# A change to a kernel

A Trainium2 kernel in raw Bass. Each change is traced through the code before it is run; then its result is given, and at the end why.

## The inputs

From the reference program:

~~~python
D_MODEL = 1024
BATCH = 1
SEQ = 1024
DEPTH = 1
DEC_BATCH = 1
DEC_SEQ = 256
PAST_LEN = 128
GRID_W = 64
WIN_H = 8
WIN_W = 16
NA_HEADS = 8
NA_HEAD_DIM = 64
D_NA = NA_HEADS * NA_HEAD_DIM
RWKV_HEADS = 8
RWKV_HEAD_DIM = 64
D_RWKV = RWKV_HEADS * RWKV_HEAD_DIM
DECAY_LORA = 64
ICLR_LORA = 64
GATE_LORA = 128
N_DIR = 2
D_FF = 4 * D_MODEL
N_BRANCH = 2
D_SHIFT = 3 * D_RWKV + N_DIR * DECAY_LORA + N_DIR * ICLR_LORA + GATE_LORA
D_IN = 3 * D_NA + D_SHIFT + N_BRANCH * D_MODEL
RMS_EPS = 1e-6
GN_EPS = 64e-5
kernel_name = 'hybrid_natten_rwkv7_encoder'
_drawn_inputs = setup_inputs
def setup_inputs(seed: int = 0) -> dict:
    key = jax.random.key(seed)
    ks = jax.random.split(key, 32)
    f32 = jnp.float32
    def nrm(k, shape, scale):
        return jax.random.normal(k, shape, f32) * scale
    return {
        'x_prompt': nrm(ks[0], (BATCH, SEQ, D_MODEL), 1.0),
        'x_sample': nrm(ks[1], (DEC_BATCH, DEC_SEQ, D_MODEL), 1.0),
        'w_in': nrm(ks[2], (DEPTH, D_MODEL, D_IN), D_MODEL ** -0.5),
        'b_gate': nrm(ks[3], (DEPTH, N_BRANCH * D_MODEL), 0.1),
        'rpb': nrm(ks[4], (DEPTH, NA_HEADS, 2 * WIN_H - 1, 2 * WIN_W - 1), 0.1),
        'mu_prev': jax.random.uniform(ks[5], (DEPTH, D_SHIFT), f32, 0.0, 0.5),
        'mu_next': jax.random.uniform(ks[6], (DEPTH, D_SHIFT), f32, 0.0, 0.5),
        'w0': jax.random.uniform(ks[7], (DEPTH, N_DIR, D_RWKV), f32, -6.0, -0.5),
        'w2': nrm(ks[8], (DEPTH, N_DIR, DECAY_LORA, D_RWKV), 0.1),
        'a0': nrm(ks[9], (DEPTH, N_DIR, D_RWKV), 0.1),
        'a2': nrm(ks[10], (DEPTH, N_DIR, ICLR_LORA, D_RWKV), 0.1),
        'g2': nrm(ks[11], (DEPTH, GATE_LORA, D_RWKV), GATE_LORA ** -0.5),
        'k_k': 0.85 + nrm(ks[12], (DEPTH, D_RWKV), 0.02),
        'k_a': 1.0 + nrm(ks[13], (DEPTH, D_RWKV), 0.02),
        'r_k': nrm(ks[14], (DEPTH, RWKV_HEADS, RWKV_HEAD_DIM), 0.1),
        'ln_w': 1.0 + nrm(ks[15], (DEPTH, D_RWKV), 0.02),
        'ln_b': nrm(ks[16], (DEPTH, D_RWKV), 0.02),
        'w_proj_a': nrm(ks[17], (DEPTH, D_NA, D_MODEL), D_NA ** -0.5),
        'w_proj_b': nrm(ks[18], (DEPTH, D_RWKV, D_MODEL), D_RWKV ** -0.5),
        'w_out': nrm(ks[19], (DEPTH, D_MODEL, D_MODEL), D_MODEL ** -0.5),
        'w_up': nrm(ks[20], (DEPTH, D_MODEL, D_FF), D_MODEL ** -0.5),
        'w_down': nrm(ks[21], (DEPTH, D_FF, D_MODEL), D_FF ** -0.5),
        'norm_pre_mix': 1.0 + nrm(ks[22], (DEPTH, D_MODEL), 0.02),
        'norm_post_mix': 1.0 + nrm(ks[23], (DEPTH, D_MODEL), 0.02),
        'norm_pre_ffn': 1.0 + nrm(ks[24], (DEPTH, D_MODEL), 0.02),
        'norm_post_ffn': 1.0 + nrm(ks[25], (DEPTH, D_MODEL), 0.02),
    }
def setup_inputs(seed=0):
    import zlib
    import numpy as np
    out = dict(_drawn_inputs(seed))
    spreads = {}
    factors = {'k_k': 10.674,
     'k_a': 3.349,
     'ln_w': 11.079,
     'ln_b': 12.224,
     'norm_post_mix': 10.631,
     'norm_pre_ffn': 39.087,
     'norm_post_ffn': 58.468,
     'rpb': 6.24}
    for name, (base, spread) in spreads.items():
        noise = np.random.default_rng([zlib.crc32(name.encode()), seed]).standard_normal(out[name].shape)
        drawn = base * np.exp(spread * noise) if base else spread * noise
        out[name] = __import__('jax').numpy.asarray(drawn.astype(out[name].dtype))
    for name, factor in factors.items():
        out[name] = (out[name] * factor).astype(out[name].dtype)
    return out
~~~

## The kernel

This version passes the check below. Parts that the changes do not touch are left out, as marked.

~~~python
import concourse.bass as bass
from concourse import mybir
from contextlib import ExitStack
import math
F32, F32R = mybir.dt.float32, mybir.dt.float32r
ACT = mybir.ActivationFunctionType
ALU = mybir.AluOpType
AX = mybir.AxisListType
P = 128
D = 1024
KD = D // P
TP, TS = 1024, 256
T = TP + TS
NT = T // P
GROUPS = ((0, 512), (512, 512), (1024, 256))
NG = len(GROUPS)
GRID_W = 64
WIN_H, WIN_W = 8, 16
HD = 64
CT = 4
D_SH = 1920
E_SH = D_SH // P
# ... lines 23 to 26 left out
NC = T // C
NC_P = TP // C
BT = 256
NB = T // BT
NB_P = TP // BT
GR = BT // C
STEPS = CT * NB
# ... lines 34 to 39 stand in the diff
NEG = -1e30
PM_MUP, PM_MUN, PM_BG, PM_G1, PM_G2 = 0, 15, 30, 46, 54
PM_RK = 62
NPC = 9
PM_EPS = PM_RK + CT * NPC
PM_ZERO = PM_EPS + 3
PM_N = PM_ZERO + 1
(W0A, W0B, A0A, A0B, K_K, K_A, R_K, LN_W, LN_B, K_1A) = range(10)
CN_ID, CN_ONES, CN_MEAN = 0, 128, 256
CN_HEADS, CN_ROWS = 384, 416
CN_N = 544
# ... lines 51 to 59 left out
def split_tiles(ctx, nc, name, shape):
    return [ctx.enter_context(nc.sbuf_tensor(f"{name}{part}", shape, mybir.dt.float32r))[
        tuple(slice(None) for _ in shape)] for part in ("h", "l")]
class Steps:
    def __init__(self, eng, sem, base=0):
        self.eng, self.sem, self.base, self.n = eng, sem, base, 0
# ... lines 66 to 70 left out
def products(nc, out, stationary, moving, first, last):
    pairs = ((0, 0), (0, 1), (1, 0))
    for n, (a, b) in enumerate(pairs):
        mm = nc.tensor.matmul(out, stationary[a], moving[b], start=first and n == 0,
                              stop=last and n == len(pairs) - 1)
    return mm
def zero_like(ap, zero):
    for _ in range(len(ap.shape) - 2):
        zero = zero.unsqueeze(1)
    return zero.to_broadcast(list(ap.shape))
def placed(nc, name, offset, shape, kind=F32):
    return nc.alloc_sbuf_tensor_at(name, shape, kind, offset=offset)[tuple(slice(None) for _ in shape)]
def carve(nc, regions):
    left = [list(r) for r in regions]
    def place(name, shape):
        size = -(-4 * math.prod(shape[1:]) // 32) * 32
        spot = next(r for r in left if r[1] - r[0] >= size)
# ... lines 88 to 94 stand in the diff
        def sem(n):
            sems.append(nc.alloc_semaphore("sc_" + n))
            return sems[-1]
# ... lines 98 to 101 left out
        joins = cs[:, CS_L:CS_L + LEVELS * 2 * C].rearrange("p (l t) -> p l t", l=LEVELS)
# ... lines 103 to 106 left out
        placed = slice(0, 32 * NG)
# ... lines 108 to 116 left out
        lw, cum, neg, icl, fac = (sb(f"sc_{n}", [P, 2, BT]) for n in ("lw", "cum", "neg", "icl", "fac"))
        by_chunk = lambda ap: ap.rearrange("p (n t) -> p n t", t=C)
        kk = [sb(f"sc_kk{n}", [P, T]) for n in range(2)]
        kds = [sb(f"sc_kds{n}", [P, T]) for n in range(2)]
        y = [sb(f"sc_y{n}", [P, T]) for n in range(2)]
        sq, bv = (sb(f"sc_{n}", [P, T]) for n in ("sq", "bv"))
# ... lines 123 to 125 left out
        XYS = [sb(f"sc_xy{h}", [P, HALF, 2, 2, C]) for h in range(2)]
        XY = [XYS[g // HALF][:, g % HALF, :, :, :] for g in range(GR)]
        AI, Q1, PT, UT = ([sb(f"sc_{n}{g}", [P, 2, C]) for g in range(GR)]
# ... lines 129 to 135 stand in the diff
        side_by_side = lambda b, at: two_banks(b)[:, at:at + 2 * C].rearrange("p (u t) -> p u t", u=2)
        Y_AT, X_AT = 0, 1
        level_bank = [g % HALF * 2 for g in range(GR)]
# ... lines 139 to 143 left out
        flips_out = ps[:, GRAM_BANK, 0:HALF * C].rearrange("p (g t) -> p g t", g=HALF)
        flip_out = [ps[:, GRAM_BANK, g % HALF * C:(g % HALF + 1) * C] for g in range(GR)]
# ... lines 146 to 152 left out
        neg_ready, exps_ready, prep_own, arr_ready, icl_used = (
# ... lines 154 to 157 left out
        first_ready, x1_ready, q_ps, q_ready, xy_ps, xy_ready = (
            sem("first"), sem("x1"), sem("q_ps"), sem("q"), sem("xy_ps"), sem("xy"))
        kept_ready, flip_ps, flipped = sem("kept"), sem("flip_ps"), sem("flipped")
        p_ps, p_ready, u_ps, u_ready, s_ps, s_ready, y_ps, y_ready = (
            sem("p_ps"), sem("p"), sem("u_ps"), sem("u"), sem("s_ps"), sem("s"), sem("y_ps"), sem("y"))
        sqk_ready, ss_ps, nrm_ready, rn_ready, rnb_ps, kk_ready = (
            sem("sqk"), sem("ss_ps"), sem("nrm"), sem("rn"), sem("rnb_ps"), sem("kk"))
        mean_ps, yc_ready, sqy_ready, var_ps, std_ready, rs_ready, rsb_ps, yn_ready = (
            sem("mean_ps"), sem("yc"), sem("sqy"), sem("var_ps"), sem("std"), sem("rs"),
            sem("rsb_ps"), sem("yn"))
# ... lines 168 to 174 stand in the diff
        across = lambda rows, u: other[rows.start] if u else rows
        col = lambda ct, n: params[:, PM_RK + ct * NPC + n:PM_RK + ct * NPC + n + 1]
        def chunk(u, g):
# ... lines 178 to 205 left out
        def nth(q, l, g):
            return ((q * 2 + g // HALF) * LEVELS + l) * HALF + g % HALF + 1
        def side_step(t):
            return divmod(t // 2 - 1 if t % 2 == 0 else t // 2, NB)
# ... lines 210 to 212 left out
        def _(sp):
            for ct in range(CT):
                sp.dma_start(wl[:, ct, :, :], lora[ct, :, :, :]).then_inc(lora_in[ct], 16)
                if ct == 0:
# ... lines 217 to 222 stand in the diff
            def prepare(q):
                ct, i = divmod(q, NB)
                a, r, b, k = (AR[q % 2][:, n, :, :] for n in range(4))
                raw_r, raw_k = sT[:, ct, :], sT[:, ct + CT, :]
                pool.wait_ge(icl_ready, q + 1)
                pool.wait_ge(cum_ready, 2 * q + 2)
                own.mark(nc.gpsimd.tensor_scalar(fac[:, :, :], icl[:, :, :], col(ct, K_A), k1a[:, ct:ct + 1],
# ... lines 230 to 234 left out
                own.wait()
                nc.gpsimd.tensor_tensor(k, fac[:, :, :], both_blocks(raw_k, i), ALU.mult).then_inc(icl_used, 1)
# ... lines 237 to 250 left out
                own.wait()
# ... lines 252 to 267 left out
                nc.gpsimd.tensor_tensor(r, both_blocks(raw_r, i), cum[:, :, :], ALU.mult).then_inc(arr_ready, 1)
            def prepare_first():
# ... lines 270 to 273 left out
                own.wait()
                own.mark(nc.gpsimd.tensor_tensor(k, fac[:, :, :], both_blocks(sT[:, CT, :], 0), ALU.mult))
                own.wait()
# ... lines 277 to 279 left out
                own.wait()
# ... lines 281 to 283 left out
                nc.gpsimd.tensor_copy(edge[0][:, :, 1], cum[:, 1, BT - C::-C]).then_inc(arr_ready, 1)
            def bonus_in(ct):
                pool.wait_ge(arr_ready, (ct + 1) * NB)
                nc.gpsimd.tensor_tensor(kds[ct % 2][:, :], sT[:, ct, :], kds[ct % 2][:, :], ALU.mult
                                        ).then_inc(rkk_ready, 1)
            def plus_bonus(ct):
                yt = y[ct % 2]
                pool.wait_ge(yn_ready, (ct + 1) * NG)
                pool.wait_ge(bv_ready, (ct + 1) * NG)
# ... lines 293 to 295 left out
            for q in range(STEPS):
                ct, i = divmod(q, NB)
                if q + 1 < STEPS:
# ... lines 299 to 305 left out
            bonus_in(CT - 1)
            for ct in range(CT - 1):
# ... lines 308 to 314 stand in the diff
                                        ).then_inc(wb_split, 1)
            c = CT - 1
            for p in range(NG):
# ... lines 318 to 324 stand in the diff
            def lora_products(q):
                ct, i = divmod(q, NB)
# ... lines 327 to 336 left out
            def gram_products(q, g):
                n = q * GR + g
                pe.wait_ge(arr_ready, q + 1)
# ... lines 340 to 375 left out
            def level_q(q, l, g):
                n = q * GR + g
                if l == 0:
                    pe.wait_ge(x1_ready, n + 1)
                    if n >= HALF:
                        pe.wait_ge(xy_ready, nth(q, 0, g) - HALF)
                else:
                    pe.wait_ge(xy_ready, nth(q, l - 1, g))
# ... lines 384 to 388 left out
            def level_xy(q, l, g):
                pe.wait_ge(q_ready, nth(q, l, g))
# ... lines 391 to 402 left out
                last.then_inc(xy_ps, 1)
            def state_in(q, g):
                i, n = q % NB, q * GR + g
                pe.wait_ge(tok_ready, n + 1)
                pe.wait_ge(xy_ready, nth(q, LEVELS - 1, g))
# ... lines 408 to 421 left out
            def solved(q, g):
# ... lines 423 to 429 left out
                last.then_inc(u_ps, 1)
# ... lines 431 to 622 left out
            pe.wait_ge(y_ready, STEPS * GR)
            pe.wait_ge(s_ready, STEPS * GR)
# ... lines 625 to 634 left out
            for n in range(2):
                pe.wait_ge(rs_ready, c * PARTS + (n + 1) * PARTS // 2)
                part = slice(n * 256, (n + 1) * 256)
                for p in range(NG):
                    at, w = part.start - in_piece(p).start, GROUPS[p][1]
                    if at >= 0:
                        last = nc.tensor.matmul(ps[:, p, at:at + 256], by_row[place(p), :], norms[1][place(p), part],
                                                start=True, stop=True)
                        if n:
# ... lines 644 to 649 stand in the diff
                ct = q // NB
                if n == 0:
                    act.wait_ge(z_ps, q + 1)
                    if q:
                        act.wait_ge(cum_ready, 2 * q)
                elif q == 1:
                    act.wait_ge(arr_ready, 1)
# ... lines 657 to 677 left out
            def k_norm(ct, bank):
                act.wait_ge(ss_ps, ct + 1)
                nc.scalar.activation(norms[0][placed, :], ps[placed, bank, :], ACT.Sqrt,
                                     bias=params[placed, PM_EPS + 2:PM_EPS + 3]).then_inc(nrm_ready, 1)
            def y_std(ct, bank):
                act.wait_ge(var_ps, ct + 1)
                nc.scalar.activation(norms[1][placed, :], ps[placed, bank, :], ACT.Sqrt, scale=1.0 / HD,
                                     bias=params[placed, PM_EPS + 1:PM_EPS + 2]).then_inc(std_ready, 1)
# ... lines 686 to 705 left out
            def level_copy(q, l, g):
                act.wait_ge(xy_ps, nth(q, l, g))
# ... lines 708 to 715 left out
            def u_copy(q, g):
                act.wait_ge(u_ps, q * GR + g + 1)
# ... lines 718 to 796 left out
            def high_half(ct):
                act.wait_ge(out_ready, (ct + 1) * NG)
                act.wait_ge(arr_ready, STEPS)
                nc.scalar.activation(ob[0][:, ct, :], sT[:, ct, :], ACT.Copy).then_inc(ob_high, 1)
            c = CT - 1
            high_half(0)
            high_half(1)
# ... lines 804 to 813 stand in the diff
                act.wait_ge(out_ready, c * NG + p + 1)
                nc.scalar.activation(ob[0][:, c, piece(p)], sT[:, c, piece(p)], ACT.Copy).then_inc(ob_high, 1)
        @block.vector
        def _(dve):
# ... lines 818 to 822 left out
            def cumulate(q, u):
                way = slice(None) if u == 0 else slice(None, None, -1)
                dve.wait_ge(lw_ready, q + 1)
                if q:
                    dve.wait_ge(arr_ready, q)
# ... lines 828 to 870 left out
            def inverse(ready, turn, norm, done):
                dve.wait_ge(ready, turn + 1)
                nc.vector.reciprocal(norm[placed, :], norm[placed, :]).then_inc(done, PARTS)
            def inverse_part(ready, turn, norm, done, k):
                dve.wait_ge(ready, turn + 1)
                part = slice(k * C, (k + 1) * C)
                nc.vector.reciprocal(norm[placed, part], norm[placed, part]).then_inc(done, 1)
# ... lines 878 to 882 left out
            def normed_y(ct, p, bank):
                yt = y[ct % 2]
                dve.wait_ge(rsb_ps, ct * NG + turn_of(ct, p) + 1)
                nc.vector.scalar_tensor_tensor(yt[:, piece(p)], yt[:, piece(p)], col(ct, LN_W),
                                               ps[:, bank, 0:GROUPS[p][1]], ALU.mult, ALU.mult
                                               ).then_inc(yn_ready, 1)
            def bonus_out(ct, p, bank):
                dve.wait_ge(bonus_ps, ct * NG + turn_of(ct, p) + 1)
                nc.vector.tensor_tensor(bv[:, piece(p)], sT[:, ct + 2 * CT, piece(p)],
                                        ps[:, bank, 0:GROUPS[p][1]], ALU.mult).then_inc(bv_ready, 1)
# ... lines 893 to 897 left out
            def gated(ct, p, bank):
                dve.wait_ge(t_ready, ct + 1)
                dve.wait_ge(gate_ps, ct * NG + turn_of(ct, p) + 1)
                nc.vector.scalar_tensor_tensor(sT[:, ct, piece(p)], y[ct % 2][:, piece(p)], col(ct, LN_B),
                                               ps[:, bank, 0:GROUPS[p][1]], ALU.add, ALU.mult
                                               ).then_inc(out_ready, 1)
# ... lines 904 to 927 left out
            def join(q, l, g):
                dve.wait_ge(q_ps, nth(q, l, g))
                nc.vector.tensor_tensor(Q1[g][:, :, :], q_out[g],
                                        joins[:, l, :].rearrange("p (u t) -> p u t", u=2), ALU.mult
                                        ).then_inc(q_ready, 1)
# ... lines 933 to 1027 left out
            dve.wait_ge(y_ready, STEPS * GR)
# ... lines 1029 to 1031 left out
            for n in range(2):
                part = slice(n * 256, (n + 1) * 256)
                nc.vector.reciprocal(norms[1][placed, part], norms[1][placed, part]).then_inc(rs_ready, PARTS // 2)
            for p in range(NG):
                bonus_out(c, p, EXTRA[p])
            for p in range(NG):
                yt = y[c % 2][:, piece(p)]
                normed_y(c, p, p)
                dve.wait_ge(yn_ready, c * NG + p + 1)
# ... lines 1041 to 1043 left out
                dve.wait_ge(gate_ps, c * NG + p + 1)
                nc.vector.tensor_tensor(sT[:, c, piece(p)], yt, ps[:, GATE_BANK[p], 0:GROUPS[p][1]], ALU.mult
                                        ).then_inc(out_ready, 1)
    nc.clear_and_free_semaphores(sems)
    nc.all_engine_barrier()
def front(nc, a, params, cn, ident, st, H, sT, bias, at_s, at_r, v_even, v_odd):
    E_QK, NDR, NX = 2 * CT, 2 * WIN_H - 1, 4
    with ExitStack() as ctx:
# ... lines 1052 to 1054 left out
        sem = lambda n: ctx.enter_context(nc.semaphore("fr_" + n))
# ... lines 1056 to 1068 left out
        ps = ctx.enter_context(nc.psum_tensor("fr_ps", [P, 8, 512], F32))
# ... lines 1070 to 1082 left out
        def _(sp):
# ... lines 1084 to 1094 left out
            sp.dma_start(params[:, :], a["params"]).then_inc(params_in, 16)
# ... lines 1096 to 1247 left out
def attention(nc, params, w_in, bias, v_even, v_odd, ident, qk, oT, at_r, gate_w, gate_raw):
# ... lines 1249 to 1256 left out
    NB = 4
# ... lines 1258 to 1260 left out
    with ExitStack() as ctx:
        zero = params[:, PM_ZERO:PM_ZERO + 1]
        put = lambda n, floats, shape: placed(nc, "at_" + n, at_r + 4 * (NODD * CT * P + floats), shape)
        sem = lambda n: ctx.enter_context(nc.semaphore("at_" + n))
# ... lines 1265 to 1267 left out
        st = [put(f"st{j}", (NB + 2) * 512 + 2 * GRID_W + 8 * j, [P, 4]) for j in range(NB)]
# ... lines 1269 to 1271 left out
        q_ready, scores, biased, exped, summed, normed = (
# ... lines 1273 to 1280 left out
        def _(pool):
# ... lines 1282 to 1291 left out
            for p in range(CT):
                for r, (q0, k0, nk, dr) in enumerate(ROWS):
                    n, j = p * NR + r, r % 2
                    pool.wait_ge(scores, n + 1)
                    nc.gpsimd.tensor_copy(qb[j][:, ::-1], qk[:, p, q0:q0 + GRID_W]).then_inc(q_ready, 1)
# ... lines 1297 to 1300 left out
        def _(pe):
# ... lines 1302 to 1304 left out
            for p in range(CT):
                for step in range(NR + 3):
                    if step < NR:
                        q0, k0, nk, dr = ROWS[step]
                        n, j = p * NR + step, step % 2
                        pe.wait_ge(q_ready, n + 1)
# ... lines 1311 to 1340 left out
        def _(act):
            act.sem_inc(exped, NB)
            act.sem_inc(turned_c, 2)
            with act.Fori(0, CT) as p:
                for step in range(NR + 2):
                    if step < NR:
                        nk, n, b = ROWS[step][2], p * NR + step, step % NB
                        act.wait_ge(biased, n + 3)
                        nc.scalar.activation(pr[b][:, 0:nk], pr[b][:, 0:nk], ACT.Exp, scale=-1.0, bias=st[b][:, 1:2],
                                             accum_out=st[b][:, 2:3]).then_inc(exped, 1)
# ... lines 1351 to 1358 left out
        def _(dve):
            dve.sem_inc(biased, 2)
            dve.sem_inc(o_ready, 2)
            for p in range(CT):
                for step in range(NR + 3):
                    if step < NR:
# ... lines 1365 to 1368 left out
                        nc.vector.tensor_tensor_reduce(
                            pr[b][:, 0:nk], s_ps[j][:, 0:nk],
                            bias[:, bass.ds(p, 1), dr * GRID_W:dr * GRID_W + nk].squeeze(1), -HD ** -0.5, 3.0e38,
                            ALU.add, ALU.min, st[b][:, 1:2]).then_inc(biased, 1)
                    if 1 <= step <= NR:
# ... lines 1374 to 1376 left out
                        nc.vector.reciprocal(st[b][:, 3:4], st[b][:, 2:3]).then_inc(summed, 1)
# ... lines 1378 to 1391 left out
def gates_and_shifted(nc, w_in, w_proj, params, H, sT, at_s, at_r, w, w_raw, gm_dram):
# ... lines 1393 to 1395 left out
    with ExitStack() as ctx:
        zero = params[:, PM_ZERO:PM_ZERO + 1]
        put = lambda n, floats, shape, kind=F32, base=at_r: placed(nc, "gp_" + n, base + 4 * floats, shape, kind)
        sem = lambda n: ctx.enter_context(nc.semaphore("gp_" + n))
# ... lines 1400 to 1404 left out
        ps = ctx.enter_context(nc.psum_tensor("gp_ps", [P, 8, 512], F32))
# ... lines 1406 to 1414 left out
        raw_ready, c0_ready, own_scaled, prev_added, shifted, lora_done = (
            sem("raw"), sem("c0"), sem("own"), sem("prev"), sem("shifted"), sem("lora"))
# ... lines 1417 to 1426 left out
        def _(sp):
# ... lines 1428 to 1432 left out
            with nc.allow_non_contiguous_dma(reason="half rows of the projection"):
                sp.dma_start(wa_raw, w_proj[:, :, 0:CT * P].rearrange("c p n -> p c n")).then_inc(wa_in, 16)
            for c in range(KD):
# ... lines 1436 to 1439 left out
                sp.dma_start(gm_dram[c, :, :, :], gm[c % 2][:, :, :]).then_inc(stored[c % 2], 16)
# ... lines 1441 to 1491 left out
        def _(act):
# ... lines 1493 to 1511 left out
            for i in range(E_SH):
# ... lines 1513 to 1519 left out
                if i == 4:
                    act.wait_ge(shifted, 3)
                    nc.scalar.activation(sT[:, E_GL, :], sT[:, E_GL, :], ACT.Sigmoid).then_inc(lora_done, 1)
                    nc.scalar.activation(sT[:, E_WL, :], sT[:, E_WL, :], ACT.Tanh).then_inc(lora_done, 1)
            act.wait_ge(lora_done, 2)
        @block.vector
        def _(dve):
# ... lines 1527 to 1534 left out
            nc.vector.tensor_tensor(c0[:, :], params[:, PM_MUP:PM_MUP + E_SH],
                                    params[:, PM_MUN:PM_MUN + E_SH], ALU.add).then_inc(c0_ready, 1)
# ... lines 1537 to 1549 left out
            for i, e in enumerate(ORDER):
                j = i % 2
                for region, (lo, hi) in enumerate(((0, TP), (TP, T))):
# ... lines 1553 to 1557 left out
                    nc.vector.scalar_tensor_tensor(
                        acc[j][:, lo + 1:hi], raw[j][:, lo:hi - 1], params[:, PM_MUP + e:PM_MUP + e + 1],
                        acc[j][:, lo + 1:hi], ALU.mult, ALU.add).then_inc(prev_added, 1)
                    dve.wait_ge(prev_added, n)
                    nc.vector.scalar_tensor_tensor(
                        sT[:, e, lo:hi - 1], raw[j][:, lo + 1:hi], params[:, PM_MUN + e:PM_MUN + e + 1],
# ... lines 1564 to 1579 stand in the diff
        wo_raw = in_r("wor", 0, [P, KD, D])
        wu_raw = [in_r(f"wur{m}", KD * D + (2 * m + 1) * D, [P, D]) for m in range(FT)]
        xs = [in_s(f"xs{j}", j * D, [P, D]) for j in range(2)]
# ... lines 1583 to 1596 left out
        mg_in = [sem(f"mg_in{c}") for c in range(KD)]
        wb_in = [sem(f"wb_in{j}") for j in range(4)]
        wo_in = [sem(f"wo_in{k}") for k in range(KD)]
        wbh_done, wb_split, woh_done, wo_split = sem("wbh"), sem("wb"), sem("woh"), sem("wo")
        m_gemm, scaled_b, m_sum, m_high, m_low = (
            sem("m_gemm"), sem("scaled_b"), sem("m_sum"), sem("m_high"), sem("m_low"))
# ... lines 1603 to 1618 left out
        NU, ND, NW = FT * NG, NT * 2, 2 * FT
# ... lines 1620 to 1623 left out
        nth = lambda g, m, b: g * NU + order[g].index((m, b))
# ... lines 1625 to 1632 left out
        def _(sp):
            def load_wb(c):
                if c >= 4:
                    sp.wait_ge(m_gemm, (c - 3) * NG)
                sp.dma_start(wb_raw[c % 4], w_proj[c, :, CT * P:2 * CT * P]).then_inc(wb_in[c % 4], 16)
            def load_mg(c):
                for n, part in enumerate((part_a, part_b)):
                    sp.dma_start(part[:, c, :], gm_dram[c, :, n, :]).then_inc(mg_in[c], 16)
            def load_wo(k):
                sp.dma_start(wo_raw[:, k, :], w_out[:, k, :]).then_inc(wo_in[k], 16)
            def load_w(g, m):
# ... lines 1644 to 1646 left out
                    src = w_up[g * FT + m, :, :]
                else:
                    if g:
# ... lines 1650 to 1666 stand in the diff
                sp.dma_start(xs[n], x[n, :, :]).then_inc(x_in[n], 16)
            for m in range(FT):
                load_w(0, m)
# ... lines 1670 to 1694 left out
        def _(pool):
            for c in range(KD):
                for g, (t0, tn) in enumerate(GROUPS):
                    u = c * NG + g
                    pool.wait_ge(m_high, u + 1)
                    own = slice(t0, t0 + tn)
# ... lines 1701 to 1715 left out
                pool.wait_ge(f_scaled, n + 1)
                pool.wait_ge(x1_in[n % 2], (n // 2 + 1) * 16)
                nc.gpsimd.tensor_tensor(f[:, n, :], f[:, n, :], xr[n % 2], ALU.add).then_inc(summed, 1)
# ... lines 1719 to 1738 stand in the diff
                    for k in range(KD):
                        if n == 0 and h == 0:
                            pe.wait_ge(wo_split, k + 1)
                        last = products(nc, pg[n % 2][:, h * 512:(h + 1) * 512],
                                        [m[:, k, n * P:(n + 1) * P] for m in H],
                                        [w[:, k, h * 512:(h + 1) * 512] for w in wo], k == 0, k == KD - 1)
                last.then_inc(gemm, 1)
            def turn(n):
                pe.wait_ge(xn_ready, n + 1)
                if n == 0:
                    pe.wait_ge(scaled_b, KD * NG)
# ... lines 1750 to 1755 left out
            def up_unit(g, m, b):
                t0, tn = GROUPS[b]
                pe.wait_ge(split, g * NW + m + 1)
                if g == 0:
                    pe.wait_ge(h_ready, min((t0 + tn) // P, NT))
# ... lines 1761 to 1771 left out
            for g in range(FG):
# ... lines 1773 to 1779 left out
                for n in range(NT):
                    pe.wait_ge(g_ready, max(nth(g, m, group_of(n)) for m in range(FT)) + 1)
                    for h in range(2):
# ... lines 1783 to 1785 left out
                        for m in range(FT):
                            last = products(nc, ps[:, 4 + d % 4, :], [t[:, m, n * P:(n + 1) * P] for t in G],
                                            [w[:, h * 512:(h + 1) * 512] for w in wd[m]], m == 0, m == FT - 1)
                        last.then_inc(down, 1)
# ... lines 1790 to 1797 stand in the diff
                    nc.scalar.activation(H[0][:, c, t0:t0 + tn], part_b[:, c, t0:t0 + tn], ACT.Copy
                                         ).then_inc(m_high, 1)
# ... lines 1800 to 1803 left out
            nc.scalar.preload_act_table(ACT.Sqrt)
            eps = params[:, PM_EPS:PM_EPS + 1]
            for n in range(NT):
# ... lines 1807 to 1810 left out
                nc.scalar.activation(s[:, 1:2], s[:, 0:1], ACT.Sqrt, scale=1.0 / D, bias=eps).then_inc(rms1, 1)
# ... lines 1812 to 1814 left out
                nc.scalar.activation(s[:, 4:5], s[:, 3:4], ACT.Sqrt, scale=1.0 / D, bias=eps).then_inc(rms2, 1)
            def high_of(g, u):
                m, b = order[g][u]
                t0, tn = GROUPS[b]
# ... lines 1819 to 1823 left out
                nc.scalar.activation(G[0][:, m, t0:t0 + tn], sq[v % 2][:, 0:tn], ACT.Copy).then_inc(g_high, 1)
            for g in range(FG):
                for u in range(NU + 1):
                    if u < NU:
# ... lines 1828 to 1832 left out
                        nc.scalar.activation(rl[v % 2][:, 0:tn], ps[:, b, 0:tn], ACT.Relu).then_inc(relu, 1)
                    if u >= 1:
                        high_of(g, u - 1)
            for n in range(NT):
                s = st[:, n, :]
# ... lines 1838 to 1841 left out
                act.wait_ge(f_squared, n + 1)
                nc.scalar.activation(s[:, 7:8], s[:, 6:7], ACT.Sqrt, scale=1.0 / D, bias=eps).then_inc(rms, 1)
# ... lines 1844 to 1860 stand in the diff
                dve.wait_ge(turned, n + 1)
                if n:
                    dve.wait_ge(h_ready, n)
                nc.vector.tensor_tensor(
                    hb, pt[n % 2].rearrange("p (k t) -> p k t", k=KD),
                    params[:, PM_G2:PM_G2 + KD].unsqueeze(2).to_broadcast([P, KD, P]),
                    ALU.mult).then_inc(hb_ready, 1)
                dve.wait_ge(hb_ready, n + 1)
                own = slice(n * P, (n + 1) * P)
                nc.vector.tensor_copy(H[0][:, :, own], hb).then_inc(h_high, 1)
                dve.wait_ge(h_high, n + 1)
                nc.vector.tensor_tensor(H[1][:, :, own], hb, H[0][:, :, own].bitcast(F32), ALU.subtract
                                        ).then_inc(h_ready, 1)
# ... lines 1874 to 1895 left out
            def low_of(g, u):
                m, b = order[g][u]
                t0, tn = GROUPS[b]
                v = g * NU + u
                dve.wait_ge(g_high, v + 1)
                nc.vector.tensor_tensor(G[1][:, m, t0:t0 + tn], sq[v % 2][:, 0:tn],
                                        G[0][:, m, t0:t0 + tn].bitcast(F32), ALU.subtract).then_inc(g_ready, 1)
            def add(g, d):
# ... lines 1904 to 1906 left out
                own = f[:, n, h * 512:(h + 1) * 512]
                if g:
                    dve.wait_ge(added, v - ND + 1)
                    nc.vector.tensor_tensor(own, own, ps[:, 4 + v % 4, :], ALU.add).then_inc(added, 1)
                else:
                    nc.vector.tensor_copy(own, ps[:, 4 + v % 4, :]).then_inc(added, 1)
            def scale(n):
                s = st[:, n, :]
                dve.wait_ge(rms, n + 1)
                nc.vector.reciprocal(s[:, 8:9], s[:, 7:8]).then_inc(inv, 1)
                dve.wait_ge(inv, n + 1)
                nc.vector.scalar_tensor_tensor(f[:, n, :], f[:, n, :], s[:, 8:9], gain2, ALU.mult, ALU.mult
# ... lines 1919 to 1924 stand in the diff
                        if v >= 2:
                            dve.wait_ge(g_ready, v - 1)
                        nc.vector.tensor_tensor(sq[v % 2][:, 0:tn], rl[v % 2][:, 0:tn], rl[v % 2][:, 0:tn], ALU.mult
# ... lines 1928 to 1935 stand in the diff
                if g == LAST:
                    dve.wait_ge(gain_in[1], 16)
# ... lines 1938 to 1943 left out
def encoder(nc, a, out):
    dram = lambda n, s: nc.dram_tensor(n, s, F32).ap()
    x1_dram, gm_dram = dram("x1_dram", [T, D]), dram("gm_dram", [KD, P, 2, T])
    with ExitStack() as ctx:
        sb = lambda n, s: ctx.enter_context(nc.sbuf_tensor(n, s, F32))
        params, cn, st = sb("params", [P, PM_N]), sb("cn", [P, CN_N]), sb("stats", [P, NT, 9])
        ident, ones, mean, by_row = (cn[:, c:c + P] for c in (CN_ID, CN_ONES, CN_MEAN, CN_ROWS))
        by_heads = cn[:, CN_HEADS:CN_HEADS + 32]
        at_h = -(-nc.sbuf_base // 32) * 32
        at_s = at_h + 2 * KD * T * 4
        at_r = at_s + E_SH * T * 4
        at_wb = at_r + KD * D * 4
        at_end = nc.sbuf_usable_end // 32 * 32
        H = split_tiles(ctx, nc, "h", [P, KD, T])
        sT = sb("sT", [P, E_SH, T])
        half = CT * P
        wb = [[placed(nc, f"wb{j}{part}", at_wb + (2 * j + n) * half * 4, [P, half], F32R)
# ... lines 1961 to 1966 stand in the diff
        v_odd = placed(nc, "v_odd", at_r, [P, (TP - GRID_W) // P, half])
        at_gw = [at_end - 2 * D * 4, at_end - 4 * D * 4, at_r + (5 * T + 16) * 4]
        gate_w = [[placed(nc, f"gw{j}{part}", at + n * D * 4, [P, D], F32R) for n, part in enumerate("hl")]
                  for j, at in enumerate(at_gw)]
        gate_raw = [placed(nc, f"gwr{j}", at + D * 4, [P, D]) for j, at in enumerate(at_gw)]
        front(nc, a, params, cn, ident, st, H, sT, bias, at_s, at_r, v_even, v_odd)
# ... lines 1973 to 1981 stand in the diff
    heads = np.kron(np.eye(2, dtype=np.float32), np.ones((HD, HD), np.float32))
    by_heads, by_row = np.zeros((P, 32), np.float32), np.zeros((P, P), np.float32)
    by_heads[:, 0:2] = heads[:, 0:P:HD]
    for p in range(NG):
        by_row[32 * p:32 * p + 2, :] = heads[0:P:HD, :]
    cn = np.concatenate([eye, heads, heads / HD, by_heads, by_row], axis=1)
    reset = np.ones(BT, np.float32)
# ... lines 1989 to 1992 left out
    before = [s < t, s > t]
# ... lines 1994 to 2008 left out
def host_layout(a):
# ... lines 2010 to 2021 left out
    params = np.concatenate([col(a["mu_prev"][0]), col(a["mu_next"][0]), col(a["b_gate"][0]),
                             col(a["norm_pre_mix"][0]), col(a["norm_pre_ffn"][0]), per_pair, eps], axis=1)
    w2, a2, g2 = (a[n][0].reshape(P, CT, P).transpose(1, 0, 2) for n in ("w2", "a2", "g2"))
    lora = np.zeros((CT, P, 5, P), np.float32)
# ... lines 2026 to 2058 left out
~~~

## The check

Each version is built for the chip and then run in the instruction-level simulator with its race detector on. The run must end, and the outputs must be finite and agree with the reference within bounds. A version can fail by a data race, a semaphore race, a deadlock, NaN or inf, wrong values, a read of memory that it has not written, or a refusal by the build. The simulator fills memory that was never written with NaN and refuses most reads of bytes that still belong to an earlier tile.

## Change 1, to the kernel above

~~~diff
--- before.py
+++ after.py
@@ -34,6 +34,9 @@
 HALF = GR // 2
 PAIRS = STEPS * 2
 P_BANK, U_BANK, GRAM_BANK, TOK_BANK = 4, 5, 6, 7
+MERGE_BANKS = (P_BANK, U_BANK, 0, TOK_BANK, 1, 2, 3, GRAM_BANK)
+AHEAD_MG, AHEAD_WB = 3, 3
+AHEAD_UNITS = 4
 LEVELS = 5
 DECAY = -0.6065306597126334
 RMS_EPS, GN_EPS, KK_EPS = 1e-6, 64e-5, 1e-12
@@ -88,7 +91,8 @@
         spot[0] += size
         return nc.alloc_sbuf_tensor_at(name, shape, F32, offset=spot[0] - size)
     return place
-def scan_mixer(nc, lora, params, cn_scan, w_proj, ident, ones, mean, by_heads, by_row, sT, ob, regions, wb, wb_raw):
+def scan_mixer(nc, lora, params, cn_scan, w_proj, ident, ones, mean, by_heads, by_row, sT, ob, regions, wb, wb_raw,
+               merge_parts, gm_dram, ps):
     with ExitStack() as ctx:
         sb = carve(nc, regions)
         sems = []
@@ -129,7 +133,6 @@
                           for n in ("ai", "q", "pt", "ut"))
         S = [sb(f"sc_s{n}", [P, 2, C]) for n in range(2)]
         kept = sb("sc_kept", [P, 2, C])
-        ps = ctx.enter_context(nc.psum_tensor("sc_ps", [P, 8, 512], F32))
         units = lambda b, lo, n: ps[:, b, lo:lo + 2 * n].rearrange("p (u t) -> p u t", u=2)
         two_banks = lambda b: ps[:, b:b + 2, :].rearrange("p b t -> p (b t)")
         apart = lambda b, at: ps[:, b:b + 2, at:at + C]
@@ -168,7 +171,8 @@
         rk_ready, rkk_ready, bonus_ps, bv_ready, t_ready, gate_ps, out_ready = (
             sem("rk"), sem("rkk"), sem("bonus_ps"), sem("bv"), sem("t"), sem("gate_ps"), sem("out"))
         ob_high, ob_low, wbh_done, wb_split = sem("obh"), sem("obl"), sem("wbh"), sem("wb")
-        wb_in = [sem(f"wb_in{j}") for j in range(2)]
+        wb_in = [sem(f"wb_in{j}") for j in range(AHEAD_WB)]
+        mg_in = [sem(f"mg_in{c}") for c in range(AHEAD_MG)]
         block = ctx.enter_context(nc.Block())
         heads = (slice(0, HD), slice(HD, P))
         other = {0: heads[1], HD: heads[0]}
@@ -217,6 +221,19 @@
                     sp.dma_start(cs[:, :], cn_scan).then_inc(cs_in, 16)
             for j in range(2):
                 sp.dma_start(wb_raw[j], w_proj[j, :, CT * P:2 * CT * P]).then_inc(wb_in[j], 16)
+            sp.wait_ge(arr_ready, STEPS)
+            sp.wait_ge(q_ready, nth(STEPS - 1, LEVELS - 1, GR - 1))
+            for c in range(AHEAD_MG):
+                if c == 2:
+                    sp.wait_ge(gate_ps, (CT - 1) * NG)
+                for n in range(2):
+                    sp.dma_start(merge_parts[n][:, c, :], gm_dram[c, :, n, :]).then_inc(mg_in[c], 16)
+            sp.wait_ge(xy_ps, nth(STEPS - 1, LEVELS - 1, GR - 1))
+            sp.wait_ge(u_ps, STEPS * GR)
+            for j in range(2, AHEAD_WB):
+                sp.dma_start(wb_raw[j], w_proj[j, :, CT * P:2 * CT * P]).then_inc(wb_in[j], 16)
+            for c in range(AHEAD_MG):
+                sp.wait_ge(mg_in[c], 32)
         @block.gpsimd
         def _(pool):
             own = Steps(pool, prep_own)
@@ -308,7 +325,7 @@
                 pool.wait_ge(ob_high, ct + 1)
                 nc.gpsimd.tensor_tensor(ob[1][:, ct, :], sT[:, ct, :], ob[0][:, ct, :].bitcast(F32), ALU.subtract
                                         ).then_inc(ob_low, 1)
-            for j in range(2):
+            for j in range(AHEAD_WB):
                 high, low = wb[j]
                 pool.wait_ge(wbh_done, j + 1)
                 nc.gpsimd.tensor_tensor(low, wb_raw[j], high.bitcast(F32), ALU.subtract
@@ -318,7 +335,7 @@
                 pool.wait_ge(ob_high, c + p + 1)
                 nc.gpsimd.tensor_tensor(ob[1][:, c, piece(p)], sT[:, c, piece(p)], ob[0][:, c, piece(p)].bitcast(F32),
                                         ALU.subtract).then_inc(ob_low, 1)
-            pool.wait_ge(wb_split, 2)
+            pool.wait_ge(wb_split, AHEAD_WB)
             pool.wait_ge(ob_low, c + NG)
         @block.tensor
         def _(pe):
@@ -644,6 +661,16 @@
                             last.then_inc(rsb_ps, 1)
             pe.wait_ge(bv_ready, c * NG + 1)
             full(GATE_BANK[2], wl[:, c, 4, :], sT[:, E_GL, :], 2, gate_ps)
+            pe.wait_ge(ob_low, c)
+            free = ((bv_ready, c * NG + 2), (bv_ready, c * NG + 3), (yn_ready, c * NG + 1), (out_ready, c * NG + 1))
+            for u in range(AHEAD_UNITS):
+                m, g = divmod(u, NG)
+                t0, tn = GROUPS[g]
+                pe.wait_ge(wb_split, m + 1)
+                pe.wait_ge(*free[u])
+                for k in range(c):
+                    products(nc, ps[:, MERGE_BANKS[u], 0:tn], [w[:, k * P:(k + 1) * P] for w in wb[m]],
+                             [o[:, k, t0:t0 + tn] for o in ob], k == 0, False)
         @block.scalar
         def _(act):
             def lora_tanh(q, n):
@@ -804,10 +831,10 @@
             for p in range(NG):
                 y_square(c, p)
             act.wait_ge(arr_ready, STEPS)
-            nc.scalar.activation(fac[:, 0, 0:1], params[:, PM_ZERO:PM_ZERO + 1], ACT.Sqrt)
+            nc.scalar.activation(kept[:, 0, 0:1], params[:, PM_ZERO:PM_ZERO + 1], ACT.Sqrt)
             y_std(c, GRAM_BANK)
             high_half(2)
-            for j in range(2):
+            for j in range(AHEAD_WB):
                 act.wait_ge(wb_in[j], 16)
                 nc.scalar.activation(wb[j][0], wb_raw[j], ACT.Copy).then_inc(wbh_done, 1)
             for p in range(NG):
@@ -1564,16 +1591,14 @@
                         acc[j][:, lo:hi - 1], ALU.mult, ALU.add)
                 nc.vector.tensor_copy(sT[:, e, TP - 1:T:TS], acc[j][:, TP - 1:T:TS]).then_inc(shifted, 1)
             dve.wait_ge(shifted, E_SH)
-def merge_and_feed_forward(nc, a, params, ident, st, H, ob, wb, wb_raw, at_h, at_s, at_r, gm_dram, x1_dram, out):
+def merge_and_feed_forward(nc, a, params, ident, st, H, ob, wb, wb_raw, merge_parts, at_s, at_r, gm_dram, x1_dram, out, ps):
     w_proj, w_out, gains, w_up, w_down = (a[n] for n in ("w_proj", "w_out", "gains", "w_up", "w_down"))
     with ExitStack() as ctx:
         zero = params[:, PM_ZERO:PM_ZERO + 1]
         sem = lambda n: ctx.enter_context(nc.semaphore("ff_" + n))
-        ps = ctx.enter_context(nc.psum_tensor("ff_ps", [P, 8, 512], F32))
-        in_h = lambda n, floats, shape, kind=F32: placed(nc, "ff_" + n, at_h + 4 * floats, shape, kind)
         in_s = lambda n, floats, shape, kind=F32: placed(nc, "ff_" + n, at_s + 4 * floats, shape, kind)
         in_r = lambda n, floats, shape, kind=F32: placed(nc, "ff_" + n, at_r + 4 * floats, shape, kind)
-        part_a, part_b = (in_h(f"m{n}", n * KD * T, [P, KD, T]) for n in range(2))
+        part_a, part_b = merge_parts
         wo = [in_s("woh", 2 * CT * T, [P, KD, D], F32R), in_r("wol", 0, [P, KD, D], F32R)]
         wu = [[in_r(f"wu{m}{part}", KD * D + (2 * m + n) * D, [P, D], F32R) for n, part in enumerate("hl")]
               for m in range(FT)]
@@ -1650,17 +1675,15 @@
                         sp.wait_ge(down, g * ND)
                     src = w_down[g * FT + m - FT, :, :]
                 sp.dma_start(w_raw[m], src).then_inc(w_ld[m], 16)
-            load_mg(0)
-            load_wb(2)
-            load_mg(1)
             load_wb(3)
             load_wo(0)
-            for c in range(2, KD):
+            load_mg(3)
+            for c in range(4, KD):
+                load_wo(c - 3)
                 load_mg(c)
-                load_wo(c - 1)
-                if c + 2 < KD:
-                    load_wb(c + 2)
-            load_wo(KD - 1)
+                load_wb(c)
+            for k in range(KD - 3, KD):
+                load_wo(k)
             sp.wait_ge(m_gemm, KD * NG)
             sp.dma_start(gain, gains[0, :].partition_broadcast(P)).then_inc(gain_in[0], 16)
             for n in range(2):
@@ -1719,20 +1742,20 @@
         @block.tensor
         def _(pe):
             for c in range(KD):
-                if c >= 2:
-                    pe.wait_ge(wb_split, c - 1)
+                if c >= AHEAD_WB:
+                    pe.wait_ge(wb_split, c - AHEAD_WB + 1)
                 for g, (t0, tn) in enumerate(GROUPS):
                     u = c * NG + g
                     if u >= 8:
                         pe.wait_ge(scaled_b, u - 7)
-                    for k in range(CT):
-                        last = products(nc, ps[:, u % 8, 0:tn], [w[:, k * P:(k + 1) * P] for w in wb[c % 4]],
+                    for k in range(CT - 1 if u < AHEAD_UNITS else 0, CT):
+                        last = products(nc, ps[:, MERGE_BANKS[u % 8], 0:tn], [w[:, k * P:(k + 1) * P] for w in wb[c % 4]],
                                         [o[:, k, t0:t0 + tn] for o in ob], k == 0, k == CT - 1)
                     last.then_inc(m_gemm, 1)
             def project(n):
                 pe.wait_ge(m_low, (KD - 1) * NG + group_of(n) + 1)
                 if n < 2:
-                    pe.wait_ge(scaled_b, 18 + 2 * n)
+                    pe.wait_ge(scaled_b, 21 + 2 * n)
                 else:
                     pe.wait_ge(scaled, n - 1)
                 for h in range(2):
@@ -1790,8 +1813,8 @@
         @block.scalar
         def _(act):
             for c in range(KD):
-                if c + 2 < KD:
-                    act.wait_ge(wb_in[(c + 2) % 4], (1 if c < 4 else 2) * 16)
+                if AHEAD_WB <= c + 2 < KD:
+                    act.wait_ge(wb_in[(c + 2) % 4], (2 if c + 2 >= AHEAD_WB + 4 else 1) * 16)
                     nc.scalar.activation(wb[(c + 2) % 4][0], wb_raw[(c + 2) % 4], ACT.Copy).then_inc(wbh_done, 1)
                 for g, (t0, tn) in enumerate(GROUPS):
                     act.wait_ge(m_sum, c * NG + g + 1)
@@ -1844,17 +1867,18 @@
         @block.vector
         def _(dve):
             for c in range(KD):
-                dve.wait_ge(mg_in[c], 32)
+                if c >= AHEAD_MG:
+                    dve.wait_ge(mg_in[c], 32)
                 for g, (t0, tn) in enumerate(GROUPS):
                     u = c * NG + g
                     own, part = part_b[:, c, t0:t0 + tn], part_a[:, c, t0:t0 + tn]
                     dve.wait_ge(m_gemm, u + 1)
-                    nc.vector.tensor_tensor(own, own, ps[:, u % 8, 0:tn], ALU.mult).then_inc(scaled_b, 1)
+                    nc.vector.tensor_tensor(own, own, ps[:, MERGE_BANKS[u % 8], 0:tn], ALU.mult).then_inc(scaled_b, 1)
                     dve.wait_ge(scaled_b, u + 1)
                     nc.vector.tensor_tensor(own, own, part, ALU.add).then_inc(m_sum, 1)
-                    if g == 0 and c + 2 < KD:
+                    if g == 0 and AHEAD_WB <= c + 2 < KD:
                         high, low = wb[(c + 2) % 4]
-                        dve.wait_ge(wbh_done, c + 1)
+                        dve.wait_ge(wbh_done, c + 3 - AHEAD_WB)
                         nc.vector.tensor_tensor(low, wb_raw[(c + 2) % 4], high.bitcast(F32), ALU.subtract
                                                 ).then_inc(wb_split, 1)
             def finish(n):
@@ -1919,6 +1943,8 @@
                                                ).then_inc(f_scaled, 1)
             for g in range(FG):
                 for u in range(NU + 1):
+                    if g == 0 and u == 1:
+                        finish(NT - 1)
                     if u < NU:
                         v, tn = g * NU + u, GROUPS[order[g][u][1]][1]
                         dve.wait_ge(relu, v + 1)
@@ -1928,8 +1954,6 @@
                                                 ).then_inc(squared, 1)
                     if u >= 1:
                         low_of(g, u - 1)
-                    if g == 0 and u == 1:
-                        finish(NT - 1)
                 if g == 0:
                     for j in range(2):
                         dve.wait_ge(x_out[j], NT // 2 * 16)
@@ -1961,6 +1985,7 @@
                for n, part in enumerate("hl")] for j in range(4)]
         wb_raw = [placed(nc, f"wbr{j}", at_wb + (2 * j + 1) * half * 4, [P, half]) for j in range(4)]
         ob = [placed(nc, f"ob{part}", at_s + slot * T * 4, [P, CT, T], F32R) for part, slot in (("h", CT), ("l", 0))]
+        merge_parts = [placed(nc, f"mg{n}", at_h + n * KD * T * 4, [P, KD, T]) for n in range(2)]
         qk = sT[:, 0:2 * CT, :]
         bias = sT[:, 2 * CT:2 * CT + 3, :].rearrange("p n t -> p (n t)").rearrange("p (n k) -> p n k", n=CT)
         v_even = placed(nc, "v_even", at_s + (2 * CT + 3) * T * 4, [P, NT, half])
@@ -1973,9 +1998,10 @@
         attention(nc, params, a["w_in"], bias, v_even, v_odd, ident, qk, sT[:, 0:CT, :], at_r, gate_w, gate_raw)
         gates_and_shifted(nc, a["w_in"], a["w_proj"], params, H, sT, at_s, at_r, gate_w, gate_raw, gm_dram)
         regions = [(at_h, at_s), (at_r, at_wb), (at_wb + 4 * half * 4, at_end)]
+        ps = ctx.enter_context(nc.psum_tensor("sc_ps", [P, 8, 512], F32))
         scan_mixer(nc, a["lora"], params, a["cs"], a["w_proj"], ident, ones, mean, by_heads, by_row, sT,
-                   ob, regions, wb, wb_raw)
-        merge_and_feed_forward(nc, a, params, ident, st, H, ob, wb, wb_raw, at_h, at_s, at_r, gm_dram, x1_dram, out)
+                   ob, regions, wb, wb_raw, merge_parts, gm_dram, ps)
+        merge_and_feed_forward(nc, a, params, ident, st, H, ob, wb, wb_raw, merge_parts, at_s, at_r, gm_dram, x1_dram, out, ps)
 def host_constants():
     import numpy as np
     eye = np.eye(P, dtype=np.float32)
~~~

### Trace

1. Hunks in order.
 - Constants: MERGE_BANKS = (4,5,0,7,1,2,3,6), AHEAD_MG = AHEAD_WB = 3, AHEAD_UNITS = 4.
 - `scan_mixer` takes `merge_parts`, `gm_dram`, `ps`; its own PSUM tensor goes.
 - Scan semaphores: three `wb_in`, three `mg_in`.
 - Scan SP: early loads of gate chunks 0..2 and of `wb_raw[2]`.
 - Scan Pool and Act: `wb` loops to three; the Sqrt dummy moves from `fac` to `kept`.
 - Scan PE: k = 0..2 of units 0..3.
 - Feed-forward: `merge_parts` and `ps` passed in, SP order, PE banks and waits, Act and DVE counts, `finish(NT - 1)` earlier.
 - Encoder: allocation of both.

2. PSUM lifetime. `ps` is entered on the encoder's stack after the front, attention and gates calls. The printed "fr_ps" and "gp_ps" allocations use those functions' own ExitStacks, already closed. One 8-bank tensor then serves both remaining phases. Partial sums may stay in it, because neither phase allocates over it.

3. Who owns the bytes of chunks 0..2? Part n chunk c is at_h + n·40960 + c·5120, so the DMAs write offsets 0..15360 and 40960..56320 of the first scan region. `carve` places scan buffers first-fit there. The earliest placements, and the sizes of `cs`, `wl`, `AR` and `norms`, lie partly in left-out lines, so the exact map cannot be formed. The waits can be tested by kind.
 - `arr_ready >= STEPS` (20) is Pool's last preparation, which consumes cum, icl, fac and raw inputs.
 - `q_ready >= nth(19,4,3)`: with four chunks per step this is ((39·5)+4)·2+2 = 400, the last `join` and so the last read of `joins`.
 - Chunk 2 adds `gate_ps >= 9`. PE completes its matmuls in order (the Trainium skill's TensorE page), so all gates for ct 0..2, and whatever PE read before them, are done.
 The waits fit a layout of constants, then LoRA weights, work tiles, kk and kds. `y` is placed after kk and kds.

4. Does a late access still hit that range? The printed one was Act's dummy write to `fac`, now `kept`. `kept` is placed near the end of the list. Are its readers finished? Act reaches the dummy after `y_square(c, p)`. The last ct's statistics are produced by PE after `pe.wait_ge(y_ready, STEPS * GR)` and the matching `s_ready` wait, so the scan's reads precede it. The dummy only writes, and its input is the zero column.

5. `wb[2]` is at_wb + 8192..12288, the first 4096 bytes of the third region, which scan buffers may hold. SP waits for the last `xy_ps` and `u_ps >= STEPS * GR` before loading. If XYS is there (2·2·2·64·4 = 2048 bytes per half if C is 64, so 4096 in all), the last `solved` has consumed it. Act's high copy waits on `wb_in[2]`, so it inherits this order. The occupant is in a left-out sum; nothing printed contradicts it.

6. Semaphores of these loads: two DMAs of 16 give each `mg_in[c]` 32, and SP waits for 32 on all three. `wb_in[2]` gets 16 and Act waits for it. The full count means landed data, by the DMA page. `gm_dram` was finished in an earlier phase.

7. Early PE units: u=0 (m0,g0) bank 4, u=1 (m0,g1) bank 5, u=2 (m0,g2) bank 0, u=3 (m1,g0) bank 7. Which reads must finish?
 - Bank 0: `normed_y(c, 0, 0)` reads it; `yn_ready >= 10` closes that.
 - Banks 4 and 5: waits `bv_ready` 11 and 12 match `EXTRA[1]` and `EXTRA[2]`. The existing wait for 10 before `GATE_BANK[2]` agrees with this pattern, as that bank reuses `EXTRA[0]`.
 - Bank 7: `out_ready >= 10` matches the first gate bank.
 EXTRA and GATE_BANK values are not printed. The sequence is coherent.

8. Operands of those units: `ob_low >= 3` says Pool finished ct 0..2, and Pool itself waited `ob_high`. `wb_split >= m+1` covers high and low of `wb[m]`. Columns k < 3 only are read. Act later writes column 3 only, so nothing overlaps.

9. Can this cycle? PE issues the last gate before waiting. Act's wb loop waits on SP, whose waits are on scan work and ct 2 gates. Out pieces on DVE need gates already issued. Pool's ct loop needs `high_half(0..2)`, all before Act's wb loop. No edge leads back to the new PE units.

10. Accumulation: `start` only at k=0, pair 0; feed-forward resumes at k=3 with start false. Each unit has its bank, and units 4..7 use 1,2,3,6, so no start clears bits of 4,5,0,7. Unit u=8 waits `scaled_b >= 1`. The three k terms plus k=3 make four, once each.

11. Feed-forward weight counters. SP loads 3,4,5,6,7; slots 3,0,1,2,3. Act runs c=1..5: slot 3 at 16, slots 0,1,2 at 16, then c=5 slot 3 at 32. All match. `load_wb(4)` waits `m_gemm` 3, the end of chunk 0, and `load_wb(7)` waits 12, the end of chunk 3. DVE waits `wbh_done >= c`: 1 at c=1, 5 at c=5. PE waits 1 at c=3 and 5 at c=7.

12. SP order: wo 0, then 1..4, then 5..7, each once; mg 3, 4..7. Does a late wo stall it? wo 5 follows `m_gemm` 12, which needs only split 1 and early DVE work. If the unseen consumers take wo k around chunk k, that is reachable. DVE skips `mg_in` for c<3; the scan's SP waits plus `nc.all_engine_barrier()` cover those chunks.

13. `project`: its predecessor waited 18 and 20, for banks 0,1 and 2,3. Now bank 0 is u=18 and bank 1 u=20, needing 21; bank 2 is u=21 and bank 3 u=22, needing 23. `21 + 2 * n` gives exactly these. `turn(0)` waits for all 24.

14. `finish(NT - 1)` now precedes the second square and `low_of(0, 0)`. Could DVE wait on PE while PE waits on it? Squared 1 is already given, so Act can do relu 1, the high half and relu 2. `turned` 10 needs PE's last turn, whose position is left out. PE is blocked only if that turn lies several units later, and h_ready 10 is needed by the last token group anyway.

15. Weighing: counts, banks and accumulation all close. The riskiest new access is the early DMA into `merge_parts` over scan tiles, closed by the `arr_ready`, `q_ready` and `gate_ps` waits as far as the layout is visible. A race there would be met first if the unseen map differed. The forecast is a pass, with that residue.

Verdict before the run: it passes the check (chance of passing: 79 in 100).

### Result

The version passed the check.

## Why change 1 passed

A near version read memory that it had not written, or went out of bounds:

~~~text
RuntimeError: Attempt to read data for psum tensor ff_ps (id: 10) accessed memory that's potentially conflicting with
  - sc_ps (line 136, 
~~~

From that version to this one:

~~~diff
--- before.py
+++ after.py
@@ -93,5 +93,5 @@
     return place
 def scan_mixer(nc, lora, params, cn_scan, w_proj, ident, ones, mean, by_heads, by_row, sT, ob, regions, wb, wb_raw,
-               merge_parts, gm_dram):
+               merge_parts, gm_dram, ps):
     with ExitStack() as ctx:
         sb = carve(nc, regions)
@@ -134,5 +134,4 @@
         S = [sb(f"sc_s{n}", [P, 2, C]) for n in range(2)]
         kept = sb("sc_kept", [P, 2, C])
-        ps = ctx.enter_context(nc.psum_tensor("sc_ps", [P, 8, 512], F32))
         units = lambda b, lo, n: ps[:, b, lo:lo + 2 * n].rearrange("p (u t) -> p u t", u=2)
         two_banks = lambda b: ps[:, b:b + 2, :].rearrange("p b t -> p (b t)")
@@ -1593,10 +1592,9 @@
                 nc.vector.tensor_copy(sT[:, e, TP - 1:T:TS], acc[j][:, TP - 1:T:TS]).then_inc(shifted, 1)
             dve.wait_ge(shifted, E_SH)
-def merge_and_feed_forward(nc, a, params, ident, st, H, ob, wb, wb_raw, merge_parts, at_s, at_r, gm_dram, x1_dram, out):
+def merge_and_feed_forward(nc, a, params, ident, st, H, ob, wb, wb_raw, merge_parts, at_s, at_r, gm_dram, x1_dram, out, ps):
     w_proj, w_out, gains, w_up, w_down = (a[n] for n in ("w_proj", "w_out", "gains", "w_up", "w_down"))
     with ExitStack() as ctx:
         zero = params[:, PM_ZERO:PM_ZERO + 1]
         sem = lambda n: ctx.enter_context(nc.semaphore("ff_" + n))
-        ps = ctx.enter_context(nc.psum_tensor("ff_ps", [P, 8, 512], F32))
         in_s = lambda n, floats, shape, kind=F32: placed(nc, "ff_" + n, at_s + 4 * floats, shape, kind)
         in_r = lambda n, floats, shape, kind=F32: placed(nc, "ff_" + n, at_r + 4 * floats, shape, kind)
@@ -2001,7 +1999,8 @@
         gates_and_shifted(nc, a["w_in"], a["w_proj"], params, H, sT, at_s, at_r, gate_w, gate_raw, gm_dram)
         regions = [(at_h, at_s), (at_r, at_wb), (at_wb + 4 * half * 4, at_end)]
+        ps = ctx.enter_context(nc.psum_tensor("sc_ps", [P, 8, 512], F32))
         scan_mixer(nc, a["lora"], params, a["cs"], a["w_proj"], ident, ones, mean, by_heads, by_row, sT,
-                   ob, regions, wb, wb_raw, merge_parts, gm_dram)
-        merge_and_feed_forward(nc, a, params, ident, st, H, ob, wb, wb_raw, merge_parts, at_s, at_r, gm_dram, x1_dram, out)
+                   ob, regions, wb, wb_raw, merge_parts, gm_dram, ps)
+        merge_and_feed_forward(nc, a, params, ident, st, H, ob, wb, wb_raw, merge_parts, at_s, at_r, gm_dram, x1_dram, out, ps)
 def host_constants():
     import numpy as np
~~~

The easiest place to break is the carry of half-finished sums between phases. The scan's PE issues `k == 0, False` for `range(c)`, c = 3, in units 0 to 3 (banks 4, 5, 0, 7). The merge resumes with `range(CT - 1 if u < AHEAD_UNITS else 0, CT)`, whose start flag is then false, so it adds to what PSUM holds.

What keeps this right is `ps = ctx.enter_context(nc.psum_tensor("sc_ps", [P, 8, 512], F32))` in `encoder`, passed to both functions. Writer and reader name one live tensor.

In the near version each function allocated its own, `sc_ps` and `ff_ps`. Its message is a refused read of `ff_ps` that potentially conflicts with `sc_ps`. The reader is likely the first resumed matmul; the message does not name it. The deciding rule comes from the message: the simulator refuses most reads, under a new tensor, of bytes that still belong to an earlier one. On the chip, by the PSUM page, data and `has_written` bits belong to physical PSUM; the near version there is not run.

Units 4 to 7 start in banks 1, 2, 3, 6, and by the PSUM page a start clears bits only in its own bank. Unit 8 reuses bank 4 after `scaled_b` reaches 1.

The trace in hindsight. The forecast was right. Step 2 decided it: "One 8-bank tensor then serves both remaining phases", with step 10 for the start flags. Recounted: `q_ready` 400 if GR is 4, the waits 21 and 23 in `project`, `wb_split` 1 to 5, and the `wb[2]` bytes 8192 to 12288 all hold. Steps 3 and 5 rested on an unprinted scan layout, step 7 on unprinted `EXTRA` and `GATE_BANK`, step 12 on unseen users of `wo`, step 14 on the unseen place of the last turn. The pass settles these for the simulator only.

To carry over. When a change leaves a partial PSUM sum for a later phase to finish, check that both phases write and read it through one tensor that stays allocated across the boundary, and that no start in between touches its bank and quadrants.
